# A change to a kernel

A Trainium2 kernel in raw Bass. Each change is traced through the code before it is run; then its result is given, and at the end why.

## The inputs

From the reference program:

~~~python
D_MODEL = 1024
BATCH = 1
SEQ = 256
DEPTH = 1
CHUNK = 128
N_SGU_GROUPS = 8
SGU_WIDTH = D_MODEL
SGU_GROUP_DIM = SGU_WIDTH // N_SGU_GROUPS
N_HEADS = 8
HEAD_DIM = 128
ATTN_WIDTH = N_HEADS * HEAD_DIM
Q_BLOCK = 128
D_FF = -(-8 * D_MODEL // (3 * 256)) * 256
EPS = 1e-6
_IN_SIZES = (SGU_WIDTH, SGU_WIDTH, ATTN_WIDTH, ATTN_WIDTH, ATTN_WIDTH, D_MODEL, D_MODEL, N_HEADS)
IN_WIDTH = sum(_IN_SIZES)
IN_SPLITS = tuple(int(s) for s in np.cumsum(_IN_SIZES)[:-1])
GRID_W = 64
N_MEM = 256
HEAD_DIM_2 = 64
MIX_WIDTH = D_MODEL
POOL_WIDTH = MIX_WIDTH // 4
POOL_WINDOWS = (2, 4, 8, 16)
POOL_GROUP = POOL_WIDTH // len(POOL_WINDOWS)
MLSTM_WIDTH = MIX_WIDTH // 4
MLSTM_HEADS = MLSTM_WIDTH // HEAD_DIM_2
MLSTM_CHUNK = 128
MLSTM_CONV = 5
ATTN_Q_WIDTH = MIX_WIDTH // 2
ATTN_Q_HEADS = ATTN_Q_WIDTH // HEAD_DIM_2
ATTN_KV_HEADS = ATTN_Q_HEADS // 4
ATTN_KV_WIDTH = ATTN_KV_HEADS * HEAD_DIM_2
ROPE_THETA = 10000.0
IN_COLS = sum(IN_SPLITS_2)
CA_HEADS = 4
N_EXPERTS = 16
def setup_inputs(seed=0):
    out = dict(first_inputs(seed))
    for name, value in second_inputs(seed + 1).items():
        if name != "x":
            out[name + "_2"] = value
    return out
def setup_inputs(seed=0):
    import zlib
    import numpy as np
    out = dict(_drawn_inputs(seed))
    spreads = {}
    factors = {'norm_mix_g_2': 2.904,
     'pool_scale_2': 4.181,
     'mlstm_norm_g_2': 6.765,
     'q_norm_g_2': 8.0,
     'k_norm_g_2': 8.0,
     'norm_mem_g_2': 8.0,
     'norm_ffn_g_2': 3.372}
    for name, (base, spread) in spreads.items():
        noise = np.random.default_rng([zlib.crc32(name.encode()), seed]).standard_normal(out[name].shape)
        drawn = base * np.exp(spread * noise) if base else spread * noise
        out[name] = jnp.asarray(drawn.astype(out[name].dtype))
    for name, factor in factors.items():
        out[name] = (out[name] * factor).astype(out[name].dtype)
    return out
~~~

## The kernel

This version passes the check below. Parts that the changes do not touch are left out, as marked.

~~~python
from contextlib import ExitStack
import numpy as np
import concourse.bass as bass
from concourse import mybir
F32 = mybir.dt.float32
F32R = mybir.dt.float32r
ALU = mybir.AluOpType
ACT = mybir.ActivationFunctionType
AX = mybir.AxisListType
P = 128
TOK, D = 256, 1024
TT = TOK // P
KT = D // P
NC = 512
# ... lines 15 to 26 left out
NE, CAP, EFF = 16, 32, 2048
# ... lines 28 to 35 left out
BODY = 2
# ... lines 37 to 48 left out
CONSTS = [("ident", P), ("le", P), ("ones", P), ("iota", CAP), ("fold", NE),
# ... lines 50 to 54 left out
ROUNDED = [("neg_gt", P), ("neg_lt", P), ("sel", H1 * P), ("ident", P)]
# ... lines 56 to 58 left out
NROUND = RCOL["ident"]
LO_ROW = 32
PAIR_ROWS = LO_ROW + H1
def constants():
# ... lines 63 to 67 left out
    r[:, RCOL["neg_gt"]:RCOL["neg_gt"] + P] = np.where(n > m, NEG, 0.0)
    r[:, RCOL["neg_lt"]:RCOL["neg_lt"] + P] = np.where(n < m, NEG, 0.0)
    for row in (0, LO_ROW):
        r[row:row + H1, RCOL["sel"]:RCOL["sel"] + H1 * P] = np.repeat(np.eye(H1), P, axis=1)
    put("ident", (m == n) * 1.0)
# ... lines 73 to 92 left out
def build(nc, A, out):
    ctx = ExitStack()
    with ctx:
# ... lines 96 to 98 left out
        def sig(name):
            if name not in sems:
                sems[name] = ctx.enter_context(nc.semaphore(name))
            return sems[name]
# ... lines 103 to 119 left out
        with ExitStack() as parts:
            for region, width, dt in (("ring", SLOTS * SLOT, F32), ("split", 4 * HALF, F32R), ("big", 3 * TT * D, F32R),
                                      ("hT", 2 * KT * TOK, F32R), ("aux", FFT * TOK, F32R), ("tail", 512, F32),
                                      ("round", NROUND + P, F32R), ("c_pair", TOK, F32R), ("m_pair", 2 * TOK, F32R),
# ... lines 124 to 126 left out
                as_f32r[region] = parts.enter_context(nc.sbuf_tensor(f"{region}_r", [P, width], dt))
# ... lines 128 to 133 left out
        round_r, c_pair, m_pair = (as_f32r[region] for region in ("round", "c_pair", "m_pair"))
# ... lines 135 to 156 left out
        def R(name, w=P, parts=P, off=0):
            return round_r[0:parts, RCOL[name] + off:RCOL[name] + off + w]
        ident = C("ident")
# ... lines 160 to 252 left out
        psB = ctx.enter_context(nc.psum_tensor("psB", [P, 4, NC], F32))
# ... lines 254 to 263 left out
        def add(name, parts, halves=None):
# ... lines 265 to 278 left out
        def add_cols(name, w, c0, n=NC, halves=None):
            src = k_major(w)
            h = KT // 2
            add(name, [(lambda s, a=a: s[:, 0:KT * n].rearrange("p (k n) -> p k n", k=KT)[:, a:a + h, :],
                        src[:, a:a + h, c0:c0 + n]) for a in (0, h)], halves)
        def add_rows(name, w, k0, nk, halves=None):
            src = k_major(w)
            h = nk // 2
            add(name, [(lambda s, a=a: s.rearrange("p (k n) -> p k n", k=4)[:, a:a + h, :],
# ... lines 288 to 295 left out
        for c in range(N_GU):
            add(f"gu{c}", [(lambda s, o=o: s.rearrange("p (k n) -> p k n", k=KT)[:, :, o:o + GU],
# ... lines 298 to 305 left out
        add("akvup", [(lambda s, o=o: s.rearrange("p (k n) -> p k n", k=KT)[:, :, o:o + 256],
                       k_major(w_in2)[:, :, c0:c0 + 256]) for o, c0 in ((0, W2["ak"]), (256, W2["up"]))], halves=NC)
# ... lines 308 to 311 left out
        add("w2b", by_head(2) + [(lambda s: s.rearrange("p (k n) -> p k n", n=D)[:, 2:4, :], k_major(w)[:, 2:4, :])], halves=D)
        add("w2a", [(lambda s: s.rearrange("p (k n) -> p k n", n=D)[:, 0:2, :], k_major(w)[:, 0:2, :])] + by_head(0))
# ... lines 314 to 379 left out
        def _(sp):
            sp.dma_start(ident, A["consts"][:, 0:P]).then_inc(sig("ident_vecs_loaded"), 16)
# ... lines 382 to 407 left out
            def expert_load(n, e=None):
# ... lines 409 to 422 left out
                if s is None:
                    for i, count, dst in SPREAD:
                        c0, c1 = int(i * NC), int((i + count) * NC)
                        sp.dma_start(dst, src[:, c0:c1]).then_inc(expert_signal(n, True), 16)
# ... lines 427 to 471 left out
        def _(pe):
# ... lines 473 to 546 left out
            def feat_major_wide(ps, name, tag=None):
                for b in range(2):
# ... lines 549 to 555 left out
                    for f in range(2):
# ... lines 557 to 560 left out
                        if tag and b == 0 and f == 0:
                            for i, x_ready in enumerate(("xh_ready", "xl_ready")):
                                for k in range(KT):
                                    pe.wait_ge(sig(x_ready), SPLIT_TURNS.index(tag) * 4 + k // 2 + 1)
                                    pe.matmul(dst[:, i * TOK:(i + 1) * TOK], hi[:, k, fs], HTS[i][:, k, :],
                                              start=(i == 0 and k == 0), stop=False, skip_group_check=True)
                        else:
                            for k in range(KT):
                                pe.matmul(dst, hi[:, k, fs], HTW[:, k, :], start=(k == 0), stop=False, skip_group_check=True)
                        if f == 0:
                            pe.wait_ge(*lo_signal(n))
                        for k in range(KT):
                            ins = pe.matmul(dst[:, 0:TOK], lo[:, k, fs], HTS[0][:, k, :], start=False, stop=(k == KT - 1),
                                            skip_group_check=True)
                    ins.then_inc(sig("piece_used"), 1)
            def keep_warm(spare, n, src=None):
                for _ in range(n):
                    pe.matmul(spare, ident, C("le", spare.shape[1]) if src is None else src, start=True, stop=True)
            def gate_partials(first, n, ps, tag=None):
                for i, x_ready in enumerate(("xh_ready", "xl_ready")):
                    for k in range(KT):
# ... lines 582 to 584 left out
                        ins = pe.matmul(ps[c:c + 32, 0, 0:TOK], GATE_W[:, o:o + 32], HTS[i][:, k, :].bitcast(F32),
                                        start=(i == 0 and k < 4), stop=(i == 1 and k >= 4), skip_group_check=True)
                return ins
            def transposes(tag, src, made=None, tiles=range(KT)):
                for t in range(TT):
# ... lines 590 to 595 left out
                    for k in tiles:
                        ins = pe.transpose(psB[:, k // 2, (k % 2) * TOK + t * P:(k % 2) * TOK + (t + 1) * P],
                                           src[:, t, k * P:(k + 1) * P], ident)
                        if t == TT - 1 and k % 2 == 1:
                            ins.then_inc(sig("turned"), 1)
            def turn_tile(tag, ps, t, x_ready):
                for k in range(KT):
                    pe.wait_ge(sig(x_ready), 2 * t + k // (KT // 2) + 1)
                    ins = pe.transpose(ps[:, k // 2, (k % 2) * TOK + t * P:(k % 2) * TOK + (t + 1) * P],
                                       X[:, t, k * P:(k + 1) * P], ident)
                    if k % 2 == 1 and t == 1:
                        ins.then_inc(sig("turned"), 1)
            def warm_up(n):
                for _ in range(n):
                    pe.matmul(psA[:, 1, 0:TOK], c_pair[:, 0:P], c_pair[:, :], start=True, stop=True)
            pe.wait_ge(sig("pair_zeroed"), 1)
            warm_up(8)
            pe.wait_ge(sig("ident_vecs_loaded"), 16 * 2)
            pe.transpose(psA[:, 0, 0:NROW], VROWS, C("ident", NROW, NROW)).then_inc(sig("cols_tr"), 1)
            warm_up(8)
            transposes("n1", X)
            keep_warm(psA[:, 1, 0:P], 4, X[:, 0, 0:P])
            pe.wait_ge(sig("cols_ready"), 1)
            tok_major_split(0, "vs0", tag="n1")
            tok_major_split(1, "vs1")
            pe.wait_ge(sig("small_loaded"), 16 * 3)
            gate_partials(0, H1, psB).then_inc(sig("f_mm"), 1)
            pe.wait_ge(sig("consts_loaded"), 16 * 2)
            pe.wait_ge(sig("rows_normed"), TT)
            for t in range(TT):
                pe.matmul(psB[:, 1, t * P:(t + 1) * P], C("ones"), DG[:, t, :], start=True, stop=True)
            def fold_f():
                pe.wait_ge(sig("f_copied"), 1)
                pe.matmul(psB[0:H1, 0, TOK:NC], C("fold", H1), FT, start=True, stop=True).then_inc(sig("f_mm"), 1)
            for c in range(2):
                pe.wait_ge(sig("vs_gelu"), c + 1)
                tok_major_split(c, f"u{c}", between=fold_f if c == 0 else None)
            pe.wait_ge(sig("wT_ready"), 1)
            pe.wait_ge(sig("vln_ready"), TT)
            for t in range(TT):
                for g in range(H1):
                    ins = pe.matmul(psB[:, 2 * t + g // 4, (g % 4) * P:(g % 4 + 1) * P], WT[:, g, :],
                                    VS[:, t, g * P:(g + 1) * P], start=True, stop=True)
                ins.then_inc(sig("mix_mm"), 1)
            for c in range(2):
                pe.wait_ge(sig("u_gelu"), c + 1)
                tok_major_split(c, f"ga{c}")
            for c in range(2):
                if c == 0:
                    pe.wait_ge(sig("ya_mix"), TT)
                else:
                    pe.wait_ge(sig("ga_sig"), 2)
                feat_major_wide((psB, psA)[c], f"q{c}")
            for c in range(2):
                pe.wait_ge(sig("q_ready"), c + 1)
                feat_major_wide((psB, psA)[c], f"k{c}")
            def scores1(grp):
                for b in range(4):
                    h = 4 * grp + b
                    if grp == 0:
                        pe.wait_ge(sig("ya_mix"), TT)
                        pe.wait_ge(sig("consts_rounded"), 1)
                        pe.wait_ge(sig("c_ready"), 1)
                        pe.wait_ge(sig("k_ready"), 1)
                        pe.wait_ge(sig("q_ready"), 1)
                    else:
                        pe.wait_ge(sig("p1_exp"), 4)
                        pe.wait_ge(sig("k_ready"), 2)
                    for t in range(TT):
# ... lines 665 to 672 stand in the diff
                if grp == 1:
                    pe.wait_ge(sig("pt1_ready"), 1)
                    pe.wait_ge(sig("yb_ready"), 1)
                for b in range(4):
                    h = 4 * grp + b
                    for j in range(3):
                        ins = pe.transpose(psB[:, b, j * P:(j + 1) * P], PB[:, h, j * P:(j + 1) * P], ident)
                ins.then_inc(sig("pt1_tr"), 1)
            def values1(grp):
                pe.wait_ge(sig("pt1_ready"), grp + 1)
                for b in range(4):
                    h = 4 * grp + b
                    o = (b % 2) * TOK
                    v = [VA[:, t, h * P:(h + 1) * P] for t in range(TT)]
                    pe.matmul(psB[:, 2 + b // 2, o:o + P], PTb[:, b, 0:P], v[0], start=True, stop=True)
                    pe.matmul(psB[:, 2 + b // 2, o + P:o + 2 * P], PTb[:, b, P:2 * P], v[0], start=True, stop=False)
                    ins = pe.matmul(psB[:, 2 + b // 2, o + P:o + 2 * P], PTb[:, b, 2 * P:3 * P], v[1], start=False, stop=True)
                ins.then_inc(sig("pv1_mm"), 1)
            scores1(0)
            pe.wait_ge(sig("k_ready"), 2)
            tok_major_split(0, "va0")
            scores1(1)
            tok_major_split(1, "va1")
            turn1(0)
            pe.wait_ge(sig("va_ready"), 1)
            tok_major_split(0, "gb0")
            values1(0)
            pe.wait_ge(sig("va_ready"), 2)
            tok_major_split(1, "gb1", rows=(0,))
            turn1(1)
            tok_major_split(1, "gb1", rows=(1,))
            pe.wait_ge(sig("pt1_ready"), 2)
            transposes("mg", YA, ("yb_ready", 1), range(0, KT // 2))
            values1(1)
            pe.wait_ge(sig("gb_sig"), 2)
            tok_major_split(0, "wout0", "mg", rows=(0,), turn="mg")
            tok_major_split(0, "wout0", "mg", rows=(1,))
            tok_major_split(1, "wout1")
            pe.wait_ge(sig("mem_loaded"), 16)
            w = cols_of("wkv0")
            for f in range(CA_H):
                if f == 2:
                    pe.wait_ge(sig("x1_ready"), 1)
                if f == CA_H - 1:
                    pe.wait_ge(sig("mk_ready"), 1)
                    transposes("n2", XN)
                for k in range(KT):
                    ins = pe.matmul((psB[:, 2, :], psA[:, 3, :])[f // 2][:, (f % 2) * TOK:(f % 2 + 1) * TOK], w[:, k, f * P:(f + 1) * P],
                                    MEMT[:, k, :], start=(k == 0), stop=(k == KT - 1))
                if f == 1:
                    ins.then_inc(sig("mk_mm"), 1)
            done(ins)
            for c in range(N_GU):
# ... lines 726 to 748 left out
                        transposes("n3", XN)
                    ins = pe.matmul(psA[:, 2 + t, :], MEMT[:, k, t * P:(t + 1) * P], w[:, k, :],
                                    start=(k == 0), stop=(k == KT - 1))
            done(ins)
            pe.wait_ge(sig("x2_ready"), 1)
            pe.wait_ge(sig("small_loaded"), 16 * 6)
            gate_partials(KT * H1, 16, psA, tag="n3").then_inc(sig("gate_mm"), 1)
            pe.wait_ge(sig("mvm_ready"), 1)
            feat_major_split(1, "mqk", rows=(0,), feats=(0,))
            pe.wait_ge(sig("gates_copied"), 1)
            for t in range(TT):
                ins = pe.matmul(psB[:, 1, t * 16:(t + 1) * 16], GT[:, t * P:(t + 1) * P], C("fold", 16), start=True, stop=True)
            ins.then_inc(sig("gates_turned"), 1)
            feat_major_split(1, "mqk", rows=(0,), feats=(1,))
            feat_major_split(1, "mqk", rows=(1,))
            pe.wait_ge(sig("gp_ready"), 1)
            le2, ler2 = cst[:, CCOL["le"]:CCOL["le"] + TOK], cst[:, CCOL["le_rev"]:CCOL["le_rev"] + TOK]
            lo_t, hi_t = slice(0, P), slice(P, TOK)
            upper = [(0, 2, le2[:, hi_t]), (1, 2, C("le")), (1, 3, ler2[:, hi_t]), (0, 3, C("le_rev")), (1, 0, ident), (0, 1, C("anti"))]
            both = [(0, 2, le2, slice(0, TOK)), (1, 3, ler2, slice(0, TOK)), (1, 2, C("le"), hi_t), (0, 3, C("le_rev"), hi_t)]
            lower = [(0, 2, le2[:, lo_t]), (1, 3, ler2[:, lo_t]), (0, 0, ident), (1, 1, C("anti"))]
            for i in range(6):
                if i < 4:
                    t, c, m, cs = both[i]
                    pe.matmul(psB[0:8, 2, cs], GPv[:, t, c, :], m, start=(i == 0), stop=(i == 3), skip_group_check=True)
                    t, c, m = lower[i]
                    pe.matmul(psB[32:40, 0, lo_t], GPv[:, t, c, :], m, start=(i == 0), stop=(i == 3), skip_group_check=True)
                t, c, m = upper[i]
                ins = pe.matmul(psB[64:72, 0, hi_t], GPv[:, t, c, :], m, start=(i == 0), stop=(i == 5), skip_group_check=True)
            ins.then_inc(sig("rows_mm"), 1)
            tok_major_split(0, "mvo", rows=(0,))
            pe.wait_ge(sig("rows_ready"), 1)
            for t in range(TT):
                ins = pe.transpose(psB[:, 0, t * P:(t + 1) * P], ROWS4[:, t * P:(t + 1) * P], ident)
            ins.then_inc(sig("tk8_tr"), 1)
            tok_major_split(0, "mvo", rows=(1,))
            def ml_products(pair):
                pe.wait_ge(sig("qm_ready"), pair + 1)
                if pair >= 1:
                    pe.wait_ge(sig("om_ready"), 2 * pair)
                for s in range(TT):
                    for i in range(2):
                        b = 64 * i
                        ins = pe.matmul(ML_PRODUCT[i][:, s * TOK:(s + 1) * TOK], QM[b:b + 64, 2 + pair, s * P:(s + 1) * P],
                                        QM[b:b + 64, pair, :], start=True, stop=True)
                ins.then_inc(sig("ml_mm"), 1)
            def ml_masks(h):
                ps = ML_SPREAD[h % 2]
                if h >= 2:
                    pe.wait_ge(sig("ex_ready"), 2 * (h - 1))
                for d, mask in enumerate(("neg_lt", "neg_gt")):
                    r = M_PAIR[d]
                    sel = R("sel", P, P, (4 * d + h) * P)
# ... lines 802 to 811 stand in the diff
                for d in range(2):
                    base = d * 130
                    a = AM[h % 2][:, d, :]
                    if d == 0:
                        parts = [(0, [(0, 0)]), (1, [(P, 0), (TOK, 1)])]
                    else:
                        parts = [(0, [(0, 0), (P, 1)]), (1, [(TOK, 1)])]
                    for t, terms in parts:
                        for i, (c0, s) in enumerate(terms):
                            ins = pe.matmul(products[:, base + t * 65:base + (t + 1) * 65], a[:, c0:c0 + P],
                                            VM[:, s, h, :], start=(i == 0), stop=(i == len(terms) - 1))
                ins.then_inc(sig("mlv_mm"), 1)
            pe.wait_ge(sig("tk8_ready"), 1)
            ml_masks(0)
            ml_products(0)
            ml_masks(1)
            pe.wait_ge(sig("mvo_ready"), 1)
            tok_major_split(0, "aq", rows=(0,))
            ml_values(0)
            ml_values(1)
            ml_masks(2)
            ml_products(1)
            ml_masks(3)
            tok_major_split(0, "aq", rows=(1,))
            ml_values(2)
            ml_values(3)
            h = KT // 2
            for b in range(2):
                for part in range(2):
                    cs = slice(part * TOK, (part + 1) * TOK)
                    for j, x, w, _ in passes("akvup", b, HTS, count=(part == 0)):
                        for t in range(TT):
                            for k in range(h):
                                ins = pe.matmul(psA[:, 2 + part, t * TOK:(t + 1) * TOK], x[:, b * h + k, t * P:(t + 1) * P], w[:, k, cs],
                                                start=(b == 0 and j == 0 and t == 0 and k == 0), stop=(b == 1 and j == 2 and k == h - 1),
                                                skip_group_check=True)
                    if b == 1 and part == 0:
                        ins.then_inc(sig("pool_mm"), 1)
                ins.then_inc(sig("piece_used"), 1)
            pe.wait_ge(sig("aq_ready"), 2)
            pe.wait_ge(sig("rope_ready"), 2)
            pe.wait_ge(sig("om_ready"), ML_H)
            for i in range(4):
                for t in range(TT):
                    ins = pe.transpose(psB[:, i // 2, (i % 2) * TOK + t * P:(i % 2) * TOK + (t + 1) * P], RQ[:, t, i, :], ident)
                if i % 2 == 1:
                    ins.then_inc(sig("qk2_tr"), 1)
            pe.wait_ge(sig("akvup_ready"), 3)
            pe.wait_ge(sig("band_loaded"), 16)
            for i in range(2):
                for s in range(TT):
                    for b in range(2):
                        g = 2 * i + b
                        ins = pe.matmul(psA[64 * b:64 * b + 64, 0, i * TOK:(i + 1) * TOK], UP[:, s, g * 64:(g + 1) * 64], band[:, g, s, :],
                                        start=(s == 0), stop=(s == 1), skip_group_check=True)
            ins.then_inc(sig("pool_mm"), 1)
            pe.wait_ge(sig("rope_ready"), 3)
            for t in range(TT):
                ins = pe.transpose(psB[:, 2, t * P:(t + 1) * P], RQ[:, t, 4, :], ident)
# ... lines 871 to 886 left out
            def at_turn(i):
# ... lines 888 to 891 left out
                for g in range(AT_KV):
                    pe.wait_ge(sig("p2_ready"), 2 * i + g + 1)
                    for t in range(TT):
                        for k in range(2):
                            ins = pe.transpose(psB[:, 2 + g, k * TOK + t * P:k * TOK + (t + 1) * P],
                                               P2[:, 2 * (i % 2) + g, t, k * P:(k + 1) * P], ident)
                    ins.then_inc(sig("pt2_tr"), 1)
            def at_values(i):
                pe.wait_ge(sig("pt2_ready"), 2 * i + 2)
                for k in range(2):
                    for g in range(AT_KV):
                        ins = pe.matmul(psB[64 * g:64 * g + 64, 2, 0:TOK], AV[:, k, g * 64:(g + 1) * 64], PT2[:, g, k, :],
                                        start=(k == 0), stop=(k == 1), skip_group_check=True)
# ... lines 905 to 967 left out
            for t in range(TT):
                for i in range(2):
                    ins = pe.transpose(psB[:, 0, i * TOK + t * P:i * TOK + (t + 1) * P], YM[:, t, i * P:(i + 1) * P], ident)
# ... lines 971 to 974 left out
            def turn_last(t, ks):
                for k in ks:
                    ins = pe.transpose(turned_last(t, k // 2)[:, (k % 2) * P:(k % 2 + 1) * P], X[:, t, k * P:(k + 1) * P], ident)
                    if k % 2 == 1:
                        ins.then_inc(sig("turned"), 1)
            def residual_sum(c, t, half):
                sl = slice(half * TOK, (half + 1) * TOK)
                return pe.matmul(psA[:, 2 * c + t, sl], ident, X[:, t, c * NC + sl.start:c * NC + sl.stop], start=(half == 0), stop=(half == 1),
                                 skip_group_check=True)
# ... lines 984 to 996 left out
            def ca_turn(h):
# ... lines 998 to 1000 left out
                for t in range(TT):
                    for k in range(2):
                        ins = pe.transpose(psA[:, 2 + h % 2, k * TOK + t * P:k * TOK + (t + 1) * P],
                                           P3[:, h, t, k * P:(k + 1) * P], ident)
# ... lines 1005 to 1064 left out
            for k in range(KT):
                wait_h("n5", k, 1)
                j = k % 4
                ins = pe.matmul(psB[32 * j:32 * j + 32, 0, 0:TOK], WR[:, k, :], HT5[:, k, :],
                                start=(k < 4), stop=(k >= 4), skip_group_check=True)
# ... lines 1070 to 1079 left out
            for t in range(TT):
                ins = pe.transpose(psB[0:NE, 1, t * P:(t + 1) * P], AFF[:, t, :], ident)
# ... lines 1082 to 1088 left out
            for t in range(TT):
                ins = pe.transpose(psB[:, 2, t * NE:(t + 1) * NE], TKW[:, t * P:(t + 1) * P], C("ident", NE, NE))
# ... lines 1091 to 1096 left out
            def gather(c0, bank=3, ks=range(KT)):
                for k in ks:
                    for t in range(TT):
                        ins = pe.matmul(psB[:, bank, TOK + k * CAP:TOK + (k + 1) * CAP], XN[:, t, k * P:(k + 1) * P],
                                        SEL[:, t, c0:c0 + CAP] if type(c0) is int else SEL[:, t, bass.ds(c0, CAP)], start=(t == 0), stop=(t == 1))
# ... lines 1102 to 1109 left out
            def expert_pair(e=None):
                for q in range(BODY):
# ... lines 1112 to 1124 left out
                    for k in range(GU_SLOTS):
# ... lines 1126 to 1133 left out
                        for o in range(2):
                            for j in range(4):
                                ins = pe.matmul(psB[32 * j:32 * j + 32, o, :], XC[:, k, :],
                                                w[4 * o + j],
                                                start=(k == 0), stop=(k == GU_SLOTS - 1), skip_group_check=True)
                        ins.then_inc(sig("slot_used"), 1)
                        if k == 3:
# ... lines 1141 to 1143 left out
                            for t in range(TT):
                                ins = pe.matmul(psB[:, 3, t * P:(t + 1) * P], GSC[:, t, :, :].rearrange("p r n -> p (r n)"),
                                                ident, start=True, stop=True)
# ... lines 1147 to 1151 left out
                    for c in range(4):
                        ins = pe.transpose(psB[:, 3, c * P:(c + 1) * P], HE[:, c * P:(c + 1) * P], ident)
# ... lines 1154 to 1161 left out
                    for j in range(DN_SLOTS):
                        if end and 0 < j < DN_SLOTS - 1:
                            keep_warm(psB[:, 3, 0:TOK], j)
                        for c2 in range(2):
# ... lines 1166 to 1169 left out
                            for n in range(2):
                                for r in range(2):
                                    c = 2 * c2 + r
                                    g = 2 * n + r
                                    if w[2 * c + n] is None:
                                        for h in range(2):
                                            ins = pe.matmul(psB[32 * g:32 * g + 32, 2, h * TOK:(h + 1) * TOK],
                                                            HTE[:, c, 32 * j:32 * j + 32], SPREAD[h - 2][2],
                                                            start=False, stop=False, skip_group_check=True)
                                        continue
                                    ins = pe.matmul(psB[32 * g:32 * g + 32, 2, :], HTE[:, c, 32 * j:32 * j + 32], w[2 * c + n],
                                                    start=(j == 0 and c2 == 0), stop=(j == DN_SLOTS - 1 and c2 == 1),
                                                    skip_group_check=True)
                        ins.then_inc(sig("slot_used"), 1)
                    pe.wait_ge(sig("e_dn"), pair_count(e, BODY, q + 1))
                    for n, t in LAST_SUMS:
                        pe.matmul(psA[:, 2 * n + t, :], GC[64 * n:64 * n + 64, t, :], DN[64 * n:64 * n + 64, :],
                                  start=False, stop=True, skip_group_check=True).then_inc(sig("sums"), 1)
# ... lines 1188 to 1192 left out
        def _(act):
# ... lines 1194 to 1200 left out
            def stream_square(x_ready, i, junk):
                t, c0, n = ((0, 0, D), (1, 0, NC), (1, NC, NC))[i]
                act.wait_ge(sig(x_ready), i + 2)
                a.activation(junk[i], X[:, t, c0:c0 + n], ACT.Square, accum_out=SS[:, i:i + 1]).then_inc(sig("squares"), 1)
# ... lines 1205 to 1223 left out
            a.activation(junkA[:, 0:1], c_pair[:, 0:1].bitcast(F32), ACT.Square)
# ... lines 1225 to 1246 left out
            a.copy(R("ident"), ident).then_inc(sig("consts_rounded"), 1)
# ... lines 1248 to 1383 left out
            def ml_exp(h):
                ps = ML_SPREAD[h % 2]
                for d in range(2):
                    act.wait_ge(sig("ml_mm"), 5 * (h // 2) + (d + 1, d + 4)[h % 2])
                    if h >= 2:
                        act.wait_ge(sig("am_ready"), 2 * (h - 2) + d + 1)
                    for s in range(TT):
                        c0, n = ((0, TOK), (TOK, P))[s] if d == 0 else ((0, P), (P, TOK))[s]
                        col = (2 * d + s) * 8 + 4 * d + h
                        ins = a.activation(EX[h % 2][:, d, c0:c0 + n], ps[:, d, c0:c0 + n], ACT.Exp, bias=TK8[:, col:col + 1])
# ... lines 1394 to 1538 left out
        def _(pool):
# ... lines 1540 to 1551 left out
            pool.dma_start(gain[:, 0:D], A["sgu_norm_g"].to_broadcast([P, D])).then_inc(sig("gain_loaded"), 16)
# ... lines 1553 to 1555 left out
            pool.dma_start(gain2, A["mix_post_g"].to_broadcast([P, D])).then_inc(sig("gain_loaded"), 16)
            pool.dma_start(brow, A["rows"].to_broadcast([P, NBROW])).then_inc(sig("small_loaded"), 16)
# ... lines 1558 to 1561 left out
            pool.dma_start(gain[:, 0:D], A["ffn_post_g"].to_broadcast([P, D])).then_inc(sig("gain_loaded"), 16)
# ... lines 1563 to 1579 left out
            cs = [C(nm, 32, P, 32).rearrange("p (a n) -> p a n", a=1).to_broadcast([P, AT_H, 32]) for nm in ("cos", "sin")]
# ... lines 1581 to 1586 left out
            for i in range(2):
                for g in range(AT_KV):
                    o = RQ[:, 1, 0:4, 64 * g:64 * g + 64].rearrange("p i (n two) -> p i n two", two=2)[:, :, :, i]
                    a, b = (turned[2 * i + j][:, 4 * g:4 * g + 4, :] for j in range(2))
                    ins = nc.gpsimd.tensor_tensor(o, a, b, (ALU.subtract, ALU.add)[i])
# ... lines 1592 to 1596 left out
            pool.dma_start(gain[:, 0:D], A["final_norm_g_2"].rearrange("(a n) -> a n", a=1).to_broadcast([P, D])).then_inc(sig("gain_loaded"), 16)
# ... lines 1598 to 1600 left out
        def _(dve):
            v = nc.vector
            chain = [0]
            def link(ins):
                chain[0] += 1
                ins.then_inc(sig("dve_chain"), 1)
                dve.wait_ge(sig("dve_chain"), chain[0])
# ... lines 1608 to 1610 left out
            def norm_rows(tag):
                link(v.tensor_tensor_reduce(XN[:, 1, :], X[:, 1, :], X[:, 1, :], 1.0, 0.0, ALU.mult, ALU.add, SS[:, 1:2]))
                dve.wait_ge(sig("squares"), NORMS.index(tag) + 1)
                root(v.tensor_scalar(VV[:, 0:2], SS[:, 0:2], 1.0 / D, EPS, ALU.mult, ALU.add), tag)
# ... lines 1615 to 1633 left out
            def post_norm(n, ps, g, halves, loaded, done_name):
# ... lines 1635 to 1640 left out
                link(v.tensor_tensor(VV[:, 0:2], SS[:, 0:2], SS[:, 2:4], ALU.add))
                root(v.tensor_scalar(VV[:, 0:2], VV[:, 0:2], 1.0 / D, EPS, ALU.mult, ALU.add), f"post{n}")
                for t in range(TT):
                    ins = v.scalar_tensor_tensor(X[:, t, :], XN[:, t, :], RR[:, t:t + 1], X[:, t, :], ALU.mult, ALU.add)
                ins.then_inc(sig(done_name), 1)
                dve.wait_ge(sig(done_name), 1)
            v.memset(c_pair[:, :].bitcast(F32), 0.0).then_inc(sig("pair_zeroed"), 1)
# ... lines 1648 to 1661 left out
            v.tensor_scalar(VV[:, 0:2], SS[:, 0:2], 1.0 / D, EPS, ALU.mult, ALU.add).then_inc(sig("mean_ready"), 1)
            dve.wait_ge(sig("root_ready"), 1)
            for t in range(TT):
                v.tensor_scalar(DG[:, t, :], ident, R1[:, t:t + 1], None, ALU.mult).then_inc(sig("rows_normed"), 1)
            split_lo("vs1")
            dve.wait_ge(sig("consts_loaded"), 16 * 2)
            v.tensor_tensor(WT, WS,
                            C("le").rearrange("p (a t) -> p a t", a=1).to_broadcast([P, H1, P]), ALU.mult).then_inc(sig("wT_ready"), 1)
# ... lines 1670 to 1677 left out
            link(v.tensor_scalar(z, z, bf_col[:, 0:1], None, ALU.add))
            v.scalar_tensor_tensor(ze, z, -1.0, z, ALU.mult, ALU.max).then_inc(sig("z1_ready"), 1)
            dve.wait_ge(sig("vs_gelu"), 2)
            for t in range(TT):
                for c in range(2):
                    ins = v.bn_stats(BN[:, t, c, :], VS[:, t, c * NC:(c + 1) * NC])
            link(ins)
            for t in range(TT):
                ins = v.bn_aggr(MV[:, t, :], BN[:, t, :, :].rearrange("p c s -> p (c s)"))
            link(ins)
            root(v.tensor_scalar(VV[:, 0:2], MV[:, :, 1], EPS, None, ALU.add), "ln")
            split_lo("u1", 0)
            dve.wait_ge(sig("gain_loaded"), 16)
            for t in range(TT):
                link(v.scalar_tensor_tensor(VS[:, t, :], VS[:, t, :], MV[:, t, 0:1], gain[:, 0:D], ALU.subtract, ALU.mult))
                v.tensor_scalar(VS[:, t, :], VS[:, t, :], RR[:, t:t + 1], None, ALU.mult).then_inc(sig("vln_ready"), 1)
            split_lo("u1", 1)
            dve.wait_ge(sig("small_loaded"), 16 * 6)
            dve.wait_ge(sig("z1_ln"), 1)
            link(v.tensor_scalar(z, z, 0.0, None, ALU.min))
            link(v.tensor_tensor(z, zl, z, ALU.subtract))
            link(v.tensor_tensor_scan(CN, z, z, 0.0, ALU.add, ALU.max))
            link(v.tensor_copy(c_pair[0:H1, :], CN))
            v.tensor_tensor(c_pair[LO_ROW:PAIR_ROWS, :], CN, c_pair[0:H1, :].bitcast(F32), ALU.subtract).then_inc(sig("c_ready"), 1)
            split_lo("ga0", 0)
            split_lo("ga0", 1)
            for t in range(TT):
                dve.wait_ge(sig("mix_mm"), t + 1)
                dve.wait_ge(sig("u_gelu"), 2)
                for g in range(H1):
                    r = ROW["b_spatial"] + g
                    ya = YA[:, t, g * P:(g + 1) * P]
                    ins = v.scalar_tensor_tensor(ya, psB[:, 2 * t + g // 4, (g % 4) * P:(g % 4 + 1) * P], cols[:, r:r + 1], ya,
                                                 ALU.add, ALU.mult)
                ins.then_inc(sig("ya_mix"), 1)
                split_lo("ga1", t)
            for c in range(2):
                dve.wait_ge(sig("ya_mix"), TT)
                dve.wait_ge(sig("ga_sig"), c + 1)
                sl = slice(c * NC, (c + 1) * NC)
                v.tensor_tensor(YA[:, :, sl], YA[:, :, sl], SG[:, :, sl], ALU.mult).then_inc(sig("yag_ready"), 1)
                split_lo(f"q{c}")
            per_token = RB.rearrange("p (a n) -> p a n", a=1).to_broadcast([P, 4, TOK])
            for c in range(2):
                dve.wait_ge(sig("part_copied"), c + 1)
                q = QT[:, 4 * c:4 * c + 4, :]
                link(v.tensor_tensor(q, q, (psB, psA)[c][:, :, 0:TOK], ALU.add))
                v.scalar_tensor_tensor(q, q, P ** -0.5, per_token, ALU.mult, ALU.mult).then_inc(sig("q_ready"), 1)
                split_lo(f"k{c}")
            def copy_k(c):
                dve.wait_ge(sig("part_copied"), 2 + c + 1)
                keys = KTt[:, 4 * c:4 * c + 4, :]
                link(v.tensor_tensor(keys, keys, (psB, psA)[c][:, :, 0:TOK], ALU.add))
# ... lines 1731 to 1736 stand in the diff
            def copy_va(c):
                after_slot(dve, f"va{c}")
                for t in range(TT):
                    ins = v.tensor_scalar(VA[:, t, c * NC:(c + 1) * NC], psA[:, 2 * c + t, :], R1[:, t:t + 1], None, ALU.mult)
                ins.then_inc(sig("va_ready"), 1)
            def gated(grp):
                dve.wait_ge(sig("pv1_mm"), grp + 1)
                dve.wait_ge(sig("gb_sig"), grp + 1)
                for b in range(4):
                    h = 4 * grp + b
                    for t in range(TT):
                        g = SG[:, t, h * P:(h + 1) * P]
                        ins = v.scalar_tensor_tensor(g, psB[:, 2 + b // 2, (b % 2) * TOK + t * P:(b % 2) * TOK + (t + 1) * P],
                                                     NM[:, 8 * t + h:8 * t + h + 1], g, ALU.mult, ALU.mult)
                link(ins)
                sl = slice(grp * NC, (grp + 1) * NC)
                v.tensor_tensor(YA[:, :, sl], YA[:, :, sl], SG[:, :, sl], ALU.add).then_inc(sig("yb_ready"), 1)
            copy_k(0)
            split_lo("va0", 0)
            copy_k(1)
            split_lo("va0", 1)
            max1(0)
            split_lo("va1")
            copy_va(0)
            max1(1)
            split_lo("gb0")
            copy_va(1)
            dve.wait_ge(sig("p1_exp"), 8)
            link(v.reciprocal(NM, LS))
            split_lo("gb1")
            gated(0)
            split_lo("wout0", 0)
            operand_lo("mg", banks=(0, 1))
            gated(1)
            split_lo("wout0", 1)
            operand_lo("mg", banks=(2, 3))
            split_lo("wout1")
            split_lo("gu0", 0)
            post_norm(1, psA, gain2, ("wout0", "wout1"), 2, "x1_ready")
            norm_rows("n2")
            split_lo("gu0", 1)
            operand_lo("n2", ROW["ffn_pre_g"])
            for c in range(N_GU):
                ps, hid = (psA, psB)[c % 2], SIL[:, c % 2, :, :]
                dve.wait_ge(sig("silu_ready"), 3 * c + 1)
                v.tensor_tensor(hid, hid, ps[:, 0:2, 0:TOK], ALU.add).then_inc(sig("gate_summed"), 1)
                split_lo(f"gu{c + 1}" if c + 1 < N_GU else "down0", 0)
                dve.wait_ge(sig("silu_ready"), 3 * c + 3)
                link(v.tensor_tensor(UPS, UPS, ps[:, 2:4, 0:TOK], ALU.add))
                link(v.tensor_tensor(hid, hid, UPS, ALU.mult))
                hi, lo = (part[:, 2 * c:2 * c + 2, :] for part in HFS)
                link(v.tensor_copy(hi, hid))
                v.tensor_tensor(lo, hid, hi.bitcast(F32), ALU.subtract).then_inc(sig("hf_ready"), 1)
# ... lines 1790 to 1797 left out
            v.tensor_tensor(w, w, g.rearrange("p (k a) -> p k a", a=1).to_broadcast([P, KT, NE]), ALU.mult).then_inc(sig("wr_ready"), 1)
# ... lines 1799 to 1804 left out
            link(v.tensor_tensor(gz, psB[:, 1, 0:32].rearrange("p (t h) -> p t h", t=TT),
                                 gb_bc.rearrange("p (a h) -> p a h", a=1).to_broadcast([P, TT, 16]), ALU.add))
# ... lines 1807 to 1815 left out
            def conv(b):
                dve.wait_ge(sig("first_tap"), b + 1)
                for j in range(1, CONV):
                    for c in (2 * b, 2 * b + 1):
                        r = ROW["mlstm_conv_w_2"] + j * 4 + c
                        ins = v.scalar_tensor_tensor(QM[:, c, :], CQ[:, c, j:j + TOK], cols[:, r:r + 1], QM[:, c, :], ALU.mult, ALU.add)
# ... lines 1822 to 1843 left out
            def ml_decay(h):
                products = ML_PRODUCT[h % 2]
                dve.wait_ge(sig("ml_mm"), 5 * (h // 2) + 3)
                for d in range(2):
# ... lines 1848 to 1854 left out
                    for c0, s0, n in pieces:
                        ins = v.scalar_tensor_tensor(AM[h % 2][:, d, c0:c0 + n], products[:, s0:s0 + n], ML_D ** -0.5,
                                                     EX[h % 2][:, d, c0:c0 + n], ALU.mult, ALU.mult)
# ... lines 1858 to 1871 left out
            def rope(pr, even, odd, cs, RTv):
                for par, outs in enumerate((even, odd)):
                    v.tensor_tensor(RTv[0], pr[0], cs[par], ALU.mult)
                    link(v.tensor_tensor(RTv[1], pr[1], cs[1 - par], ALU.mult))
                    op = ALU.subtract if par == 0 else ALU.add
                    for o, sel in outs:
                        ins = v.tensor_tensor(o, sel(RTv[0]), sel(RTv[1]), op)
# ... lines 1879 to 1881 left out
            for t in (1, 0):
                if t == 0:
                    dve.wait_ge(sig("q2_squares"), 1)
                v.tensor_tensor(QK[:, t, 0:AT_H, :], psA[:, t, :].rearrange("p (h d) -> p h d", d=AT_D),
                                qg_bc.rearrange("p (a d) -> p a d", a=1).to_broadcast([P, AT_H, AT_D]), ALU.mult).then_inc(sig("aq_gained"), 1)
            split_lo("akvup", 1)
            for t in range(TT):
                dve.wait_ge(sig("q2_squares"), t + 1)
                ins = v.tensor_reduce(VV[:, 10 * t:10 * t + AT_H], RQ[:, t, 0:4, :].rearrange("p i (g d) -> p (i g) d", d=AT_D), AX.X, ALU.add)
            ins.then_inc(sig("aq_ready"), 1)
            dve.wait_ge(sig("aq_ready"), 1)
            v.tensor_scalar(VV_T[:, :, 0:AT_H], VV_T[:, :, 0:AT_H], 1.0 / AT_D, EPS, ALU.mult, ALU.add).then_inc(sig("mean_ready"), 1)
            dve.wait_ge(sig("aq_gained"), 2)
            pr = QK[:, 0, 0:AT_H, :].rearrange("p h (n two) -> p h n two", two=2)
            cs = [C(nm, 32).rearrange("p (a n) -> p a n", a=1).to_broadcast([P, AT_H, 32]) for nm in ("cos", "sin")]
# ... lines 1897 to 1900 left out
            for t in range(TT):
                ins = v.tensor_tensor(KK[:, t, :, :], KK[:, t, :, :],
                                      kg_bc.rearrange("p (a d) -> p a d", a=1).to_broadcast([P, AT_KV, AT_D]), ALU.mult)
# ... lines 1904 to 1907 left out
            for t in range(TT):
                ins = v.tensor_reduce(VV[:, 10 * t + AT_H:10 * t + 10], RQ[:, t, 4, :].rearrange("p (g d) -> p g d", d=AT_D), AX.X, ALU.add)
            link(ins)
            v.tensor_scalar(VV_T[:, :, AT_H:10], VV_T[:, :, AT_H:10], 1.0 / AT_D, EPS, ALU.mult, ALU.add).then_inc(sig("mean_ready"), 1)
            for t in range(TT):
                pr = KK[:, t, :, :].rearrange("p h (n two) -> p h n two", two=2)
                cs = [C(nm, 32, P, 32 * t).rearrange("p (a n) -> p a n", a=1).to_broadcast([P, AT_KV, 32]) for nm in ("cos", "sin")]
# ... lines 1915 to 1920 left out
            for t in range(TT):
                ks = RQ[:, t, 4, :].rearrange("p (h d) -> p h d", d=AT_D)
                ins = v.tensor_tensor(ks, ks, RS[:, 10 * t + 8:10 * t + 10].rearrange("p (h a) -> p h a", a=1).to_broadcast([P, AT_KV, AT_D]), ALU.mult)
# ... lines 1924 to 1943 left out
            def ml_out(step):
# ... lines 1945 to 1954 left out
                elif step == 1:
                    link(v.tensor_tensor(OM16[:, :, 0:64], OM16[:, :, 0:64],
                                         RR[:, 0:16].rearrange("p (a o) -> p a o", o=1).to_broadcast([P, 16, 64]), ALU.mult))
                elif step == 2:
                    for t in range(TT):
                        ins = v.tensor_tensor(YM[:, t, :].rearrange("p (h d) -> p h d", d=64), OM[:, :, 0, t, 0:64], OM[:, :, 1, t, 0:64], ALU.add)
                    link(ins)
                    link(v.tensor_tensor(sq, ey, ey, ALU.mult))
                elif step == 3:
                    link(v.tensor_reduce(MLV[:, 0:8], sq, AX.X, ALU.add))
                    v.tensor_scalar(MLV[:, 0:8], MLV[:, 0:8], 1.0 / ML_D, EPS, ALU.mult, ALU.add).then_inc(sig("mean_ready"), 1)
                elif step == 4:
                    dve.wait_ge(sig("root_ready"), list(ROOTS).index("ml") + 1)
                    link(v.tensor_tensor(ey, ey, RR[:, 0:8].rearrange("p (a o) -> p a o", o=1).to_broadcast([P, 8, 64]), ALU.mult))
                    dve.wait_ge(sig("mvo_ready"), 2)
                    link(v.tensor_tensor(YM, YM, OG, ALU.mult))
                    v.tensor_tensor(YM, YM, mg_bc.rearrange("p (a n) -> p a n", a=1).to_broadcast([P, TT, 256]), ALU.mult).then_inc(sig("ym_ready"), 1)
# ... lines 1972 to 1996 left out
            def residual_mean(tag):
                dve.wait_ge(sig("squares"), 3 + 3 * (tag == "n5") + 3)
                link(v.tensor_tensor(SS[:, 1:2], SS[:, 1:2], SS[:, 2:3], ALU.add))
                v.tensor_scalar(VV[:, 0:2], SS[:, 0:2], 1.0 / D, EPS, ALU.mult, ALU.add).then_inc(sig("mean_ready"), 1)
# ... lines 2001 to 2003 left out
            for t in range(TT):
                for c in range(2):
# ... lines 2006 to 2010 left out
                    v.tensor_tensor(X[:, t, sl], X[:, t, sl], psA[:, 2 * c + t, :], ALU.add).then_inc(sig("x3_ready"), 1)
# ... lines 2012 to 2037 left out
            for t in range(TT):
                for c in range(2):
# ... lines 2040 to 2044 left out
                    v.tensor_tensor(X[:, t, sl], X[:, t, sl], psB[:, 2 * c + t, :], ALU.add).then_inc(sig("x4_ready"), 1)
# ... lines 2046 to 2056 left out
            v.tensor_tensor(AFF, AFF, T_a[:, 4:6].rearrange("p (t a) -> p t a", a=1).to_broadcast([P, TT, NE]), ALU.mult).then_inc(sig("lg_ready"), 1)
# ... lines 2058 to 2071 left out
            def select(t0, t1, e0, e1):
                n = (t1 - t0) * (e1 - e0)
                se = SEL[:, t0:t1, e0 * CAP:e1 * CAP].rearrange("p t (e s) -> p (t e) s", s=CAP)
                return v.tensor_tensor(se, POST[:, t0:t1, e0:e1].rearrange("p t (e a) -> p (t e) a", a=1).to_broadcast([P, n, CAP]),
                                       C("iota", CAP).rearrange("p (a s) -> p a s", a=1).to_broadcast([P, n, CAP]), ALU.is_equal)
            select(0, TT, 0, 1).then_inc(sig("sel_ready"), 1)
            ffn_g = cols[:, ROW["norm_ffn_g_2"]:ROW["norm_ffn_g_2"] + KT].rearrange("p (k a) -> p k a", a=1)
            def next_tokens(count, bank=3, ks=slice(0, KT)):
                dve.wait_ge(sig("e_gathered"), count)
                n = ks.stop - ks.start
                return v.tensor_tensor(XC[:, ks, :], psB[:, bank, TOK + ks.start * CAP:TOK + ks.stop * CAP].rearrange("p (k n) -> p k n", k=n),
                                       ffn_g[:, ks, :].to_broadcast([P, n, CAP]), ALU.mult)
# ... lines 2084 to 2089 left out
            for t in range(TT):
                se = SEL[:, t, 0:NE * CAP].rearrange("p (e s) -> p e s", s=CAP)
                ge = GS[:, t, :].rearrange("p (e s) -> p e s", s=CAP)
                link(v.tensor_tensor(ge, se, AFF[:, t, :].rearrange("p (e a) -> p e a", a=1).to_broadcast([P, NE, CAP]), ALU.mult))
            def expert_pair(e=None):
                for q in range(BODY):
                    c0 = pair_count(e, BODY * CAP, q * CAP)
                    for t in range(TT):
                        gs = GS[:, t, c0:c0 + CAP] if e is None else GS[:, t, bass.ds(c0, CAP)]
                        ins = v.tensor_copy(GSC[:, t, :, :], gs.rearrange("p (a s) -> p a s", a=1).to_broadcast([P, 4, CAP]))
# ... lines 2100 to 2115 left out
            for i, (c, t) in enumerate(LAST_SUMS):
                dve.wait_ge(sig("post_squares"), 8 + i + 1)
                if c == 1:
                    link(v.tensor_tensor(VV[:, t:t + 1], SS[:, i - 1:i], SS[:, i:i + 1], ALU.add))
                    v.tensor_scalar(VV[:, t:t + 1], VV[:, t:t + 1], 1.0 / D, EPS, ALU.mult, ALU.add).then_inc(sig("mean_ready"), 1)
# ... lines 2121 to 2153 left out
~~~

## The check

Each version is built for the chip and then run in the instruction-level simulator with its race detector on. The run must end, and the outputs must be finite and agree with the reference within bounds. A version can fail by a data race, a semaphore race, a deadlock, NaN or inf, wrong values, a read of memory that it has not written, or a refusal by the build. The simulator fills memory that was never written with NaN and refuses most reads of bytes that still belong to an earlier tile.

## Change 1, to the kernel above

~~~diff
--- before.py
+++ after.py
@@ -665,8 +665,7 @@
                         n = (t + 1) * P
                         o = t * P
                         pe.matmul(psB[:, b, o:o + n], QT[:, h, t * P:(t + 1) * P], KTt[:, h, 0:n], start=True, stop=False)
-                        pe.matmul(psB[:, b, o:o + n], R("sel", P, P, h * P), c_pair[:, 0:n], start=False, stop=False)
-                        ins = pe.matmul(psB[:, b, o + t * P:o + n], R("ident"), R("neg_gt"), start=False, stop=True)
+                        ins = pe.matmul(psB[:, b, o:o + n], R("sel", P, P, h * P), c_pair[:, 0:n], start=False, stop=True)
                 ins.then_inc(sig("s1_mm"), 1)
             def turn1(grp):
                 pe.wait_ge(sig("p1_exp"), 8)
@@ -802,10 +801,10 @@
                     o = ps[:, d, :]
                     for s in range(TT):
                         c0, j0, n = ((0, 0, TOK), (TOK, P, P))[s] if d == 0 else ((0, 0, P), (P, 0, TOK))[s]
-                        diag = c0 + s * P - j0
-                        pe.matmul(o[:, c0:c0 + n], sel, r[:, j0:j0 + n], start=True, stop=False)
-                        ins = pe.matmul(o[:, diag:diag + P], R("ident"), R(mask), start=False, stop=True)
-                    ins.then_inc(sig("ml_mm"), 1)
+                        pe.matmul(o[:, c0:c0 + n], sel, r[:, j0:j0 + n], start=True, stop=False, skip_group_check=True)
+                    pe.matmul(o.rearrange("p (a n) -> p a n", n=TOK)[:, :, 0:P], R("ident"),
+                              R(mask).rearrange("p (a n) -> p a n", a=1).to_broadcast([P, 2, P]),
+                              start=False, stop=True, skip_group_check=True).then_inc(sig("ml_mm"), 1)
             def ml_values(h):
                 products = ML_PRODUCT[h % 2]
                 pe.wait_ge(sig("am_ready"), 2 * h + 2)
@@ -1731,6 +1730,11 @@
                 v.tensor_tensor(keys, keys, per_token, ALU.mult).then_inc(sig("k_ready"), 1)
             def max1(grp):
                 dve.wait_ge(sig("s1_mm"), grp + 1)
+                mask = R("neg_gt").bitcast(F32).rearrange("p (a n) -> p a n", a=1).to_broadcast([P, 4, P])
+                for t in range(TT):
+                    diagonal = psB[:, :, 2 * t * P:(2 * t + 1) * P]
+                    ins = v.tensor_tensor(diagonal, diagonal, mask, ALU.add)
+                link(ins)
                 for t in range(TT):
                     ins = v.tensor_reduce(NM[:, 8 * t + 4 * grp:8 * t + 4 * grp + 4], psB[:, :, t * P:t * P + (t + 1) * P], AX.X, ALU.max, negate=True)
                 ins.then_inc(sig("nm1_ready"), 1)
~~~

### Trace

1. The diff, hunk by hunk.
 - `scores1`: the mask matmul is dropped. The `sel`/`c_pair` matmul becomes the last of its group (`stop=True`) and the one whose `ins` raises `s1_mm`. It touches psB banks 0 to 3, columns 0:384.
 - `ml_masks`: the per-`s` mask matmul is replaced by one per `d`, issued after both `s` passes. It has a strided output and a broadcast `R(mask)`, and it raises `ml_mm`. For one head it touches the two banks of `ML_SPREAD[h % 2]`.
 - `max1`: two in-place VectorE adds of `neg_gt` on psB and a `link` come before the reduces.

2. Hunk 1, coverage. For t=0, `o`=0 and `n`=128, so the group covers columns 0:128. For t=1, `o`=128 and `n`=256, so it covers 128:384. The removed mask hit `o + t*P` to `o + n`, which is 0:128 and 256:384. Both remaining matmuls of each t cover the same range and run back to back, `start=True` and then `start=False`. The t=1 start clears the bank's bits, but t=0 has already received both of its terms and needs no further accumulation. The sums before masking are therefore right.

3. Hunk 1, semaphore. `ins.then_inc(sig("s1_mm"), 1)` stands outside the `b` loop, so it fires once per group, on the last matmul of b=3, t=1. The Trainium skill's TensorE page says MATMULs start and complete in program order, so this covers all four banks. `max1` waits for `grp + 1`, that is 1 and then 2. The count is unchanged.

4. Hunk 3, placement. `2 * t * P:(2 * t + 1) * P` gives 0:128 for t=0 and 256:384 for t=1, the same two blocks that the removed matmul masked. The old product was identity transposed times `neg_gt`, which is `neg_gt` itself, so adding `neg_gt` row by row is equivalent. The mask is [P,4,P] with a zero step over the four banks, and the diagonal is [P,4,P]. The shapes agree.

5. Hunk 3, legality. The add has one PSUM tensor input and one SBUF input and writes fp32 to PSUM. The VectorE limit of one PSUM tensor input holds, and the output is 4 bytes wide. Both operands start at partition 0, and input and output are exactly the same range.

6. Hunk 3, order. Is `neg_gt` written before VectorE reads it? In group 0, PE executes `pe.wait_ge(sig("consts_rounded"), 1)` before the scores whose completion raises `s1_mm`, and VectorE waits on `s1_mm`. The old PE read of the mask had that same guard, so the read is ordered through it. Could a reduce read an unmasked score? `link(ins)` waits for the second add, and VectorE is strict FIFO, so the first add is covered too. `nm1_ready` rises only after the reduces. The ACT exponential of these scores is left out, but its bias is the negated maximum that those reduces produce.

7. Hunk 3, bank sharing. After `scores1(0)` PE goes on to `tok_major_split(0, "va0")`, whose result `copy_va` reads from `psA`. `scores1(1)` waits for `p1_exp` at 4 before it writes psB again, and `turn1` waits for 8. VectorE's new writes fall inside a window in which it was already reading these banks. No new conflict shows.

8. Hunk 2, column positions. For d=0, s=0 has `c0`=0, `j0`=0, `n`=256, with the old `diag` at 0. For s=1, `c0`=256, `j0`=128, `n`=128, with `diag` = 256+128-128 = 256. For d=1, s=0 has columns 0:128 and `diag` 0. For s=1, `c0`=128, `j0`=0, `n`=256, with `diag` = 128+128-0 = 256. The new output view takes the first 128 columns of each 256 block, 0:128 and 256:384. These are the right places provided `o` is a 512-column bank. The definition of `ML_SPREAD` is left out, so that width is not visible. Output and moving operand are both [128,2,128], 256 columns within one bank.

9. Hunk 2, `ml_mm` count. There was one increment per `d` and there still is one. `ml_exp` waits on values such as 5*(h//2)+1 and +2 for h=0, which still correspond to the end of each `d`. The increment now sits on the last matmul of that `d`.

10. Hunk 2, accumulation bits. Does the late mask still add at both blocks? Take h=0, d=0, with all three matmuls in one bank and all four quadrants (`sel` has 128 columns).
 - s=0, `start=True`, columns 0:256: the bank's bits are cleared, the row spread is written, and the bits of 0:256 are set.
 - s=1, `start=True`, columns 256:384: the Trainium skill's PSUM page states that a `first_mm` matmul clears the bits of the whole 2 KiB bank on the quadrants it writes, whichever bytes it writes. The bits of 0:256 go clear while their data stay. The bits of 256:384 are set.
 - mask, `start=False`, columns 0:128 and 256:384: at 256:384 the bit is set and the mask adds. At 0:128 the bit is clear, so the matmul overwrites. The spread of `r` there is lost and only 0 or NEG remains.

11. The same for d=1. s=0 writes 0:128. s=1 starts at 128:384 and clears the bits of 0:128. The mask then overwrites 0:128 and adds on 256:384. Every head and both directions lose the row term in the first diagonal block. In the old order each mask matmul came before the next `start=True`, so the clear did no harm. `skip_group_check=True` turns off a check and does not restore the bits.

12. Is the loss harmless? `ml_exp` reads `ps[:, d, c0:c0 + n]` from column 0 and computes exp(spread + `TK8`). For 0:128 it now computes exp(`TK8`) under the mask, with no row term. `ml_decay` multiplies that into `AM`, and `ml_values` uses columns 0:128 of `AM` as the s=0 term for the first token tile in both directions. The error is not a common factor: other terms, such as d=1 columns 128:256 from s=1, keep their row term. The result flows through `OM` and `YM` towards the mixer output.

13. Does it stay finite? `TK8` holds gate sums whose sizes come from lines left out. If they exceed about 88, the exponential overflows and inf would appear. No printed line shows such a size, so finite wrong values are the more likely form.

14. Weighing. The attention half of the change closes on `link(ins)` and the `s1_mm` wait. The mLSTM half loses a partial sum on every schedule through the second `start=True` in the bank, with no ordering fault and no stuck wait. The forecast is wrong values, with overflow to inf as the lesser possibility and a refused view of `ML_SPREAD` a remote one.

Verdict before the run: it gives wrong values (chance of passing: 4 in 100).

### Result

The version produced NaN or inf.

~~~text
NonfiniteError: dt.float32@psA_set+1536:[[2048, 128], [1, 128]]_acted has 7262 nonfinite elements, 44.32373046875%
~~~

## Trying a fix

Steps 10 to 12 found this, and step 13 its overflow. `psA_set+1536` is column 0 of psA's bank 3, 128 columns wide: the d=1, s=0 read in `ml_exp`, on a likely `ML_SPREAD` bank. The 7262 nonfinite elements fit exp(`TK8`) without its row term.

~~~diff
--- before.py
+++ after.py
@@ -802,5 +802,5 @@
                     for s in range(TT):
                         c0, j0, n = ((0, 0, TOK), (TOK, P, P))[s] if d == 0 else ((0, 0, P), (P, 0, TOK))[s]
-                        pe.matmul(o[:, c0:c0 + n], sel, r[:, j0:j0 + n], start=True, stop=False, skip_group_check=True)
+                        pe.matmul(o[:, c0:c0 + n], sel, r[:, j0:j0 + n], start=(s == 0), stop=False, skip_group_check=True)
                     pe.matmul(o.rearrange("p (a n) -> p a n", n=TOK)[:, :, 0:P], R("ident"),
                               R(mask).rearrange("p (a n) -> p a n", a=1).to_broadcast([P, 2, P]),
~~~

Only s=0 now clears the bank's bits. The s=1 columns, 256:384 or 128:384, are disjoint from it and still clear, so s=1 overwrites stale data there. All of 0:384 is then set, and the single mask matmul adds to both diagonal blocks. Counts, waits and space stay the same. The remaining risk is a hidden fault after the mLSTM exponential or in the attention mask, whose ordering steps 6 and 7 support. Chance of passing: 92 in 100.

The patched version passed the check.

The run confirms that clearing the bank's written-bits only once per `d` removes the fault, and the check found no second one behind it; it was not run on a chip. The patch cures the fault and gives up nothing: the one mask matmul per `d` stays. The `scores1` and `max1` hunks passed only together with this one, so neither is proven alone. The link to an `ML_SPREAD` bank rests on a left-out line.

## Why change 1 failed

The PSUM page's rule decides the case: a start clears the written-bits of the whole 2 KiB bank on the quadrants written, and a matmul without start overwrites where the bit is clear. In the earlier passing kernel each mask matmul preceded the next start. By the same page's measured rule a chip would lose the row term too (not run).

The trace in hindsight. Steps 10 and 11 found the cause. Step 13 went wrong: "No printed line shows such a size, so finite wrong values are the more likely form." It took an unseen magnitude as evidence for a finite result.

The printed code pointed the other way. Most of the `upper`, `both` and `lower` matmuls multiply `GPv` by the `le` and `le_rev` constants (`C("le")`, `C("le_rev")`, `le2` and `ler2`), which suggests running sums over up to 256 tokens. `ROWS4`, transposed into psB just before `tk8_ready`, is the likely source of `TK8`. The `sel` term is added to that bias inside one exponential, so step 12's exp(`TK8`) had lost the term that could hold the argument down, and an argument above about 88 overflows fp32. Those lines make overflow a serious candidate, though they do not prove a size.

The simulator's finiteness check stopped the failing run at an activation. Step 14's ranking and the verdict repeat the error. The refused view of `ML_SPREAD` that step 14 called remote did not occur, and the patched version keeps that view and passes.

To carry over. When a matmul that adds to a PSUM bank is moved behind another `start=True` in that bank and on a quadrant that it writes, check which written-bits survive. If the lost term feeds an exponential beside a bias of running sums, weigh overflow before calling the result finite.
